# A change to a kernel

A Trainium2 kernel in raw Bass. Each change is traced through the code before it is run; then its result is given, and at the end why.

## The inputs

From the reference program:

~~~python
D_MODEL = 2048
BATCH = 1
SEQ = 256
DEPTH = 1
MIX_WIDTH = D_MODEL
DIFF_WIDTH = MIX_WIDTH // 2
MLA_WIDTH = MIX_WIDTH - DIFF_WIDTH
DIFF_HEAD_DIM = 64
DIFF_V_DIM = 2 * DIFF_HEAD_DIM
DIFF_HEADS = DIFF_WIDTH // DIFF_V_DIM
DIFF_ROT_DIM = DIFF_HEAD_DIM // 4
ROPE_THETA = 500000.0
LAMBDA_INIT_STD = 0.1
MLA_V_DIM = 128
MLA_HEADS = MLA_WIDTH // MLA_V_DIM
MLA_NOPE_DIM = 128
MLA_ROPE_DIM = 64
MLA_ROPE_THETA = 10000.0
Q_LORA_RANK = D_MODEL // 4
KV_LORA_RANK = D_MODEL // 8
D_FF = 4 * D_MODEL
Q_BLOCK = 128
NORM_EPS = 1e-6
N_MOD = 6
DIFF_Q_COLS = DIFF_HEADS * 2 * DIFF_HEAD_DIM
DIFF_K_COLS = DIFF_HEADS * 2 * DIFF_HEAD_DIM
DIFF_V_COLS = DIFF_HEADS * DIFF_V_DIM
IN_COLS = DIFF_Q_COLS + DIFF_K_COLS + DIFF_V_COLS + Q_LORA_RANK + KV_LORA_RANK + MLA_ROPE_DIM
HEAD_DIM = 128
MOBA_HEADS = 8
MOBA_BLOCK = 256
MOBA_TOPK = 3
DSA_HEADS = 8
IDX_HEADS = 16
IDX_DIM = 64
DSA_TOPK_MAX = 256
D_FF_2 = 4 * D_MODEL
ROPE_THETA_2 = 10000.0
Q_CHUNK = 32
RMS_EPS = 1e-6
def setup_inputs(seed=0):
    out = dict(first_inputs(seed))
    for name, value in second_inputs(seed + 1).items():
        if name != "x":
            out[name + "_2"] = value
    return out
def setup_inputs(seed=0):
    import zlib
    import numpy as np
    out = dict(_drawn_inputs(seed))
    spreads = {}
    factors = {'g_norm_mix': 5.476,
     'lambda_q1': 3.966,
     'lambda_k1': 5.527,
     'lambda_q2': 8.0,
     'lambda_k2': 8.0,
     'g_diff_sub': 4.765,
     'g_q_a': 8.0,
     'g_kv_a': 6.742,
     'g_norm_ffn': 2.827,
     'g_pre_mix_2': 2.905,
     'g_post_mix_2': 16.339,
     'g_pre_ffn_2': 49.662,
     'g_post_ffn_2': 89.151}
    for name, (base, spread) in spreads.items():
        noise = np.random.default_rng([zlib.crc32(name.encode()), seed]).standard_normal(out[name].shape)
        drawn = base * np.exp(spread * noise) if base else spread * noise
        out[name] = __import__('jax').numpy.asarray(drawn.astype(out[name].dtype))
    for name, factor in factors.items():
        out[name] = (out[name] * factor).astype(out[name].dtype)
    return out
~~~

## The kernel

This version passes the check below. Parts that the changes do not touch are left out, as marked.

~~~python
from contextlib import ExitStack
import numpy as np
import concourse.bass as bass
from concourse import mybir
ALU = mybir.AluOpType
ACT = mybir.ActivationFunctionType
AX = mybir.AxisListType
F32 = mybir.dt.float32
F32R = mybir.dt.float32r
I32 = mybir.dt.int32
P = 128
D = 2048
S = 256
QT = S // P
KT = D // P
# ... lines 16 to 19 left out
Q_RANK, KV_RANK = D // 4, D // 8
FF = 4 * D
QUARTERS = FF // D
# ... lines 23 to 31 left out
NC = 512
CHUNK = CK * NC
FULL, HALF = KT // CK, KT // CK // 2
RAW, SPLIT = 4, 4
MIDDLE = 4
START = 4
ADA = 2
# ... lines 39 to 44 stand in the diff
              ("qb", 4, 4 * (Q_RANK // P // CK)), ("kvb", 4, 4), ("out1", 8, 4 * FULL), ("ff1", 8 * QUARTERS, 8 * FULL * QUARTERS),
              ("qk2a", 4, 4 * FULL), ("v2a", 2, 2 * FULL), ("qi2", 2, 2 * FULL), ("ki2", 1, FULL),
              ("qk2b", 4, 4 * FULL), ("v2b", 2, 2 * FULL), ("gates", 8, 8 * FULL), ("moba", 4, 4 * HALF), ("dsa", 4, 4 * HALF), ("o2", 4, 4 * FULL),
              ("ff2", 8 * QUARTERS, 8 * FULL * QUARTERS)]
    first, chunk, group = {}, 0, 0
    for name, groups, chunks in phases:
        first[name] = (chunk, group)
        chunk, group = chunk + chunks, group + groups
    first["end"] = (chunk, group)
    return first
def constants():
    def turn(dim, half, width=P):
        m = np.zeros((P, P), np.float32)
        for j in range(P):
            r = j % dim
            if r < half:
                m[j + half, j] = -1.0
            elif r < 2 * half:
                m[j - half, j] = 1.0
# ... lines 64 to 77 left out
    parts = [("ident", np.eye(P)), ("ones", np.ones((P, P))), ("turn64", turn(64, 32)),
# ... lines 79 to 88 left out
    return np.ascontiguousarray(np.concatenate([m for _, m in parts], 1).astype(np.float32)), at
# ... lines 90 to 102 left out
def build(nc, A, out, at):
# ... lines 104 to 108 left out
    w_ada = [flat("w_ada"), flat("w_ada_2")]
# ... lines 110 to 113 left out
    with ctx:
        def sb(name, shape, dt=F32):
            return ctx.enter_context(nc.sbuf_tensor(name, shape, dt))
        def sem(name):
            return ctx.enter_context(nc.semaphore(name))
# ... lines 119 to 129 left out
        silu = sb("silu", [P, 3 * KT])
# ... lines 131 to 138 left out
        with nc.sbuf_tensor("proj", [P, 56, S], F32) as proj:
# ... lines 140 to 142 left out
        ps = ctx.enter_context(nc.psum_tensor("ps", [P, 8, 512], F32))
# ... lines 144 to 146 left out
        ident, ones = const("ident"), const("ones")
# ... lines 148 to 158 left out
        pair_tiles = [[ada_ring[0][:, :], ada_ring[1][:, :]], [work[:, 0, :], work[:, 1, :]],
# ... lines 160 to 178 left out
        DQ, DK, DV, QL, KL, KPE, VM, QN, QR, KN = 0, 8, 16, 24, 28, 52, 24, 32, 40, 44
# ... lines 180 to 184 left out
        consts_landed, x_landed, out_stored = sem("consts_landed"), sem("x_landed"), sem("out_stored")
        raw_landed = [sem(f"raw_landed{i}") for i in range(RAW)]
        start_landed = [sem(f"start_landed{i}") for i in range(START)]
        ada_landed = [sem(f"ada_landed{i}") for i in range(ADA)]
        hi_ready, lo_ready, weights_used = sem("hi_ready"), sem("lo_ready"), sem("weights_used")
        group_out = sem("group_out")
        squared, ff_hi, gate_exp, gate_plus, gated = (sem(n) for n in ("squared", "ff_hi", "gate_exp", "gate_plus", "gated"))
        relued = sem("relued")
        ada_used, acc_cleared, seg_reduced, mod_ready = (sem(n) for n in ("ada_used", "acc_cleared", "seg_reduced", "mod_ready"))
        wide_ready, rows_summed, rows_copied = sem("wide_ready"), sem("rows_summed"), sem("rows_copied")
        SUMMED = {seg: k + 1 for k, seg in enumerate((4, 5, 6, 7, 8, 9, 10, 11))}
        SUM_BANK = {4: 5, 5: 4, 6: 5, 7: 6, 8: 6, 9: 4, 10: 6, 11: 4}
        TURN_BANK = {4: 7, 5: 7, 6: 4, 7: 5, 8: 7, 9: 4, 10: 7, 11: 7}
        SUM_ROWS = {4: proj[:, 8:10, :], 8: proj[:, 48:50, :], 9: work[:, 0, 0:NC], 10: work[:, 0, 0:NC], 11: work[:, 2, 0:NC]}
        SUM_ROWS.update({5 + k: proj[:, 48 + 2 * k:50 + 2 * k, :] for k in range(3)})
        SUM_ROWS = {seg: v if seg in (9, 10, 11) else v.rearrange("p a n -> p (a n)") for seg, v in SUM_ROWS.items()}
        scale_tiles = ([ada_ring[u][:, :] for u in range(2)]
                      + [proj[:, 8 + 4 * k:12 + 4 * k, :].rearrange("p t n -> p (t n)") for k in range(4)])
        scale_landed = [sem(f"scale_landed{i}") for i in range(6)]
        pair_landed = [sem(f"pair_landed{i}") for i in range(PAIRS)]
        vecs_turned, vecs_ready, silu_exp = (sem(n) for n in ("vecs_turned", "vecs_ready", "silu_exp"))
        lam_exp_in, lam_exp, lam_row, lam_spread, lam_ready = (sem(n) for n in ("lam_exp_in", "lam_exp", "lam_row", "lam_spread", "lam_ready"))
        pos_ready, pos_spread, pos_copied, pool_step, angle_ready, sin_ready = (
            sem(n) for n in ("pos_ready", "pos_spread", "pos_copied", "pool_step", "angle_ready", "sin_ready"))
        x_turned, x_ready = sem("x_turned"), sem("x_ready")
        dve_link = sem("dve_link")
        sq_ready, sq_added, sum_spread, normed, n_hi, acts_ready = (
            sem(n) for n in ("sq_ready", "sq_added", "sum_spread", "normed", "n_hi", "acts_ready"))
        mean_ready, root_taken = sem("mean_ready"), sem("root_taken")
        rows_block, turned_block, mods_block = sem("rows_block"), sem("turned_block"), sem("mods_block")
        y_cleared = sem("y_cleared")
        stat_copied = sem("stat_copied")
        stat_ready, stat_read, rs_diagonal, rs_spread = (sem(n) for n in ("stat_ready", "stat_read", "rs_diagonal", "rs_spread"))
        x_updated = sem("x_updated")
        shift_step, shift_roped = sem("shift_step"), sem("shift_roped")
        turned, rope_step, roped, scored, masked, row_max, neg_max, exp_done, inv_sum, second_scaled, probs_ready = (
            sem(n) for n in ("turned", "rope_step", "roped", "scored", "masked", "row_max", "neg_max", "exp_done",
                             "inv_sum", "second_scaled", "probs_ready"))
        p_turned, pT_ready, pv_done, o_stored = (sem(n) for n in ("p_turned", "pT_ready", "pv_done", "o_stored"))
        dn_sq, dn_sum, dn_diagonal, dn_spread, dn_normed, dn_hi = (
            sem(n) for n in ("dn_sq", "dn_sum", "dn_diagonal", "dn_spread", "dn_normed", "dn_hi"))
        o_hi, o_split = sem("o_hi"), sem("o_split")
        wi_turned, wi_copied, ix_scored, ix_relu, ix_summed = (
            sem(n) for n in ("wi_turned", "wi_copied", "ix_scored", "ix_relu", "ix_summed"))
        y_turned, y_copied = sem("y_turned"), sem("y_copied")
        PARTS = {first[p][0] + c: k for p, k in (("kvlat", 2), ("qb", 4), ("ki2", 2)) for c in range(FULL)}
# ... lines 231 to 238 stand in the diff
        KINDS = {"diff": (0, 4), "mla": (4, 2), "moba": (6, 2), "dsa": (8, 2)}
        SCALE = {"diff": DIFF_DH ** -0.5, "mla": (MLA_NOPE + MLA_ROPE) ** -0.5, "moba": P ** -0.5, "dsa": P ** -0.5}
        def mla_banks(i, t):
            b = 4 + 2 * ((i + t) % 2)
# ... lines 243 to 288 left out
        norm_at = {name: i for i, (name, _) in enumerate(NORMS)}
        block = ctx.enter_context(nc.Block())
        @block.sync
        def _(sp):
            def load(dst, src):
                sp.dma_start(dst, src).then_inc(consts_landed, 16)
# ... lines 295 to 305 left out
            sp.dma_start(xtok(), A["x"][0].rearrange("(t p) d -> p t d", p=P)).then_inc(x_landed, 16)
            def start_slot(n, src):
                if n >= START:
                    sp.wait_ge(ada_used, ADA * (n - START + 1))
                sp.dma_start(start_ring[n % START].rearrange("p (t n) -> p t n", n=src.shape[2]), src).then_inc(start_landed[n % START], 16)
            def scale_tile(k):
                start_slot(k, w_ada[0][k * P:(k + 1) * P, D:2 * D].rearrange("(t p) n -> p t n", p=P))
            def shift_tile(b, m):
                rows = w_ada[0][2 * P * m:2 * P * (m + 1), b * 2 * NC:(b + 1) * 2 * NC]
                start_slot(KT + 8 * b + m, rows.rearrange("(t p) n -> p t n", p=P))
            def chunk(n, d, *parts):
                if n >= RAW:
                    sp.wait_ge(lo_ready, n - RAW + 1 + d)
                for dst, src in parts:
# ... lines 320 to 329 stand in the diff
            def scale_half(m):
                k, u, half = m // 2, m % 2, D // ADA
                if m < 2:
                    sp.wait_ge(ada_used, ADA * (4 * KT - 1))
                elif m < 4:
                    sp.wait_ge(scored, 8)
                elif m < 6:
                    sp.wait_ge(pv_done, 4)
                else:
                    sp.wait_ge(ada_used, ADA * 4 * KT + m - 5)
                sp.dma_start(scale_tiles[m % 6], w_ada[0][k * P:(k + 1) * P, 4 * D + u * half:4 * D + (u + 1) * half])\
                    .then_inc(scale_landed[m % 6], 16)
            def slot(n, width=NC):
                return raw[n % RAW][:, 0:CK * width].rearrange("p (t n) -> p t n", n=width)
            def groups(n0, d, w, col, per, t0=0):
                for u in range(2):
                    for c in range(per):
                        n = n0 + u * per + c
                        chunk(n, d, (slot(n), w[:, bass.ds(t0 + CK * c, CK), bass.ds(col + u * NC, NC)]))
            def loop(phase, w, col, pairs, per=FULL):
                n0 = first[phase][0]
                with sp.Fori(0, pairs) as i:
                    groups(n0, i * (2 * per), w, i * (2 * NC) + col, per)
            w = tiled["w_in"]
            def start_chunk(n):
                b, (c, g) = n // PER_BLOCK, block_chunks[n % PER_BLOCK]
                k = 8 * b + CK * c
                chunk(n, 0, (slot(n), w[:, k:k + CK, g * NC:(g + 1) * NC]))
# ... lines 358 to 361 left out
            for j in range(PER_BLOCK):
# ... lines 363 to 367 left out
            for j in range(PER_BLOCK):
                start_chunk(PER_BLOCK + j)
            for c in range(FULL):
                n = FIRST + c
                chunk(n, 0, (slot(n), w[:, CK * c:CK * c + CK, OPEN * NC:(OPEN + 1) * NC]))
            groups(first["v1"][0], 0, w, 4 * NC, FULL)
            for c in range(FULL):
                n = first["qlat"][0] + c
                chunk(n, 0, (slot(n), w[:, CK * c:CK * c + CK, 6 * NC:7 * NC]))
            for c in range(FULL):
                n = first["kvlat"][0] + c
                rows = w[:, CK * c:CK * c + CK, 7 * NC:7 * NC + 320]
# ... lines 380 to 388 left out
            for c in range(4):
                n = first["kvb"][0] + c
                chunk(n, 0, (slot(n), tiled["w_kv_b"][:, :, c * NC:(c + 1) * NC]))
            for p, (g, q, c) in enumerate(OUT1):
                n = first["out1"][0] + p
                chunk(n, 0, (slot(n), tiled["w_out"][:, CK * c:CK * c + CK, q * NC:(q + 1) * NC]))
# ... lines 395 to 419 left out
            for q in range(4):
                sp.wait_ge(y_copied, QT * (q + 1))
                sp.dma_start(out[0][:, q * NC:(q + 1) * NC].rearrange("(t p) n -> p t n", p=P), out_tok[:, :, q * NC:(q + 1) * NC])\
                    .then_inc(out_stored, 16)
            sp.wait_ge(out_stored, 16 * 4)
        N_CONSTS = 16 * (1 + sum(len(r) for r in VEC_ROWS) + 4 + 1)
        @block.gpsimd
        def _(pool):
            step = [0]
            def segment(n0, w, seg):
                half = D // ADA
                def tile(k, d):
                    for u in range(ADA):
                        pool.wait_ge(ada_used, ADA * (k - 1) + u + 1 + d * ADA)
# ... lines 434 to 468 left out
            for s in range(5, 2 * N_MOD):
                if s == 5:
# ... lines 471 to 473 left out
                    pool.wait_ge(ada_used, ADA * KT * 5)
# ... lines 475 to 482 left out
        def _(act):
            def split_chunk(n, d=0):
# ... lines 485 to 487 left out
                if n >= SPLIT:
                    act.wait_ge(weights_used, n - SPLIT + 1 + d)
                nc.scalar.activation(hi[n % SPLIT][:, :], raw[n % RAW][:, :], ACT.Copy).then_inc(hi_ready, 1)
            def group(n, g, per=FULL, d=0, dg=0, kind="plain", up=0, dup=0, tile=None, batches={}, after={}):
                for c in range(per):
                    split_chunk(n + c + SPLIT, d)
                    if c in after:
                        after[c]()
                    if c in batches:
                        index_relu(batches[c])
                if kind == "up":
                    act.wait_ge(acts_ready, split_done["ffn" if up < 4 * QUARTERS else "preffn"])
                    act.wait_ge(squared, up + 1 + dup)
                    nc.scalar.activation(f_acts[:, tile, 0:S], cross[:, :, :], ACT.Copy).then_inc(ff_hi, 1)
                if kind == "gate":
                    act.wait_ge(weights_used, n + per + d)
                    act.wait_ge(group_out, g)
                    nc.scalar.activation(cross[:, :, :], out_banks(g), ACT.Exp, scale=-1.0).then_inc(gate_exp, 1)
# ... lines 506 to 560 left out
            nc.scalar.activation(silu[:, 0:2 * KT], vecs[:, c0:c0 + 2 * KT], ACT.Exp, scale=-1.0).then_inc(silu_exp, 1)
# ... lines 562 to 572 left out
            def copy_rows(seg):
                act.wait_ge(ada_used, ADA * KT * (seg + 1))
                act.wait_ge(turned_block, BLOCKS + 1) if seg == 2 else act.wait_ge(seg_reduced, seg - 2)
                nc.scalar.activation(mod_rows, ps[:, 6, :], ACT.Copy).then_inc(rows_copied, 1)
            def copy_block(i):
                act.wait_ge(ada_used, ADA * (KT + 8 * i))
# ... lines 579 to 588 left out
            for b in range(BLOCKS):
                n0 = PER_BLOCK * b
# ... lines 591 to 595 left out
                act.wait_ge(mods_block, b + 2)
# ... lines 597 to 600 left out
                for j in range(4, PER_BLOCK - (b == 0)):
                    split_chunk(n0 + j)
            for j in range(SPLIT):
                split_chunk(FIRST + j)
            act.wait_ge(angle_ready, 1)
            nc.scalar.activation(tables[:, :, :], tables[:, :, :], ACT.Sin).then_inc(sin_ready, 1)
            group(FIRST, OPEN)
# ... lines 608 to 618 left out
            def diff_store(i):
                act.wait_ge(pv_done, i + 1)
                nc.scalar.activation(proj[:, DQ + 2 * i:DQ + 2 * i + 2, :], ps[:, 7, :].rearrange("p (j n) -> p j n", n=S), ACT.Copy)\
                    .then_inc(o_stored, 1)
            def diff_step(i, extra={}):
                def at_1():
                    if i > 0:
                        diff_store(i - 1)
                    diff_exp(i, 0)
                hooks = {1: at_1, 4: lambda: diff_exp(i, 1), 5: lambda: diff_pT_copy(i, 0), 7: lambda: diff_pT_copy(i, 1)}
                hooks.update(extra)
                return hooks
            def copy_sums(*segs):
                for seg in segs:
                    act.wait_ge(rows_summed, SUMMED[seg])
                    nc.scalar.activation(SUM_ROWS[seg], ps[:, SUM_BANK[seg], :], ACT.Copy).then_inc(rows_copied, 1)
            def query_latent():
# ... lines 636 to 642 stand in the diff
            def key_latent():
                act.wait_ge(group_out, first["qb"][1])
                square("kvlat", 0, proj[:, KL:KL + 2, :])
            def last_diff():
                diff_store(3)
                copy_rows(3)
            def head_squares():
                act.wait_ge(o_stored, 4)
                for h in range(2):
                    nc.scalar.activation(work[:, h, :], proj[:, DQ + 4 * h:DQ + 4 * h + 4, :], ACT.Square).then_inc(dn_sq, 1)
# ... lines 653 to 738 left out
                        group(n0 + (8 * e + u) * FULL, g0 + 8 * e + u, kind="up", up=up0 + 4 * e + u, tile=slice(4 * u, 4 * u + 4),
                              after={} if u else {2: lambda: copy_sums(5, 6, 7)})
# ... lines 741 to 798 left out
        def _(dve):
# ... lines 800 to 811 left out
            def ada(u, n, place, d=0, dcol=None):
                col = n % KT + KT * (n // KT >= N_MOD)
                col = silu[:, bass.ds((d if dcol is None else dcol) + col, 1)]
                part = work[:, bass.ds(place + u, 1), :]
                dve.wait_ge(ada_landed[u], 16 * (n - 5 * KT + 1) + d * 16)
                dve.wait_ge(ada_used, ADA * (n - 1) + u + 1 + d * ADA)
                V.scalar_tensor_tensor(part, ada_ring[u][:, :].unsqueeze(1), col, part, ALU.mult, ALU.add).then_inc(ada_used, 1)
# ... lines 819 to 823 left out
            def finish_row(seg):
                dve.wait_ge(seg_reduced, seg - 1)
                b = VEC["b_ada"] + seg * KT
                V.tensor_tensor(mods[:, seg * KT:(seg + 1) * KT].rearrange("p (j c) -> p j c", c=4),
                                ps[:, TURN_BANK.get(seg, 7), :].rearrange("p (c j n) -> p n j c", c=4, j=4)[:, 0],
                                vecs[:, b:b + KT].rearrange("p (j c) -> p j c", c=4), ALU.add).then_inc(mod_ready, 1)
            def group(n, g, per=FULL, d=0, dg=0, tiles=4, adas=(), out=None, middle=None, batches={}, after={}, out_first=False):
                halves = ADA * len(adas)
                for c in range(per):
                    if not (out_first and c == per - 1):
                        split_chunk(n + c + SPLIT, d)
                    for h in range(c * halves // per, (c + 1) * halves // per):
                        ada(h % ADA, *adas[h // ADA])
                    if middle is not None and c == MIDDLE + 1:
                        middle()
                    if c in after:
                        after[c]()
                    if c - 1 in batches:
                        index_sum(batches[c - 1])
                dve.wait_ge(weights_used, n + per + d)
                out(out_banks(g, tiles))
                if out_first:
                    split_chunk(n + per - 1 + SPLIT, d)
# ... lines 847 to 869 left out
            def down(tile):
                def run(left):
                    V.tensor_tensor(y[:, tile, :], y[:, tile, :], left, ALU.add).then_inc(group_out, 1)
                return run
            def gates(tile, k):
                def run(left):
                    dve.wait_ge(gate_exp, k + 1)
                    V.tensor_scalar(cross[:, :, :], cross[:, :, :], 1.0, None, ALU.add).then_inc(gate_plus, 1)
# ... lines 878 to 884 left out
            def add_gated(tile, other, k):
                def run(left):
# ... lines 887 to 889 left out
                    V.tensor_tensor(proj[:, tile, :], proj[:, tile, :], cross[:, :, :], ALU.add).then_inc(group_out, 1)
# ... lines 891 to 893 left out
            def add_squares(name, q):
                dve.wait_ge(sq_ready, piece0[name] + q + 1)
                if q:
                    if adds0[name] + q > 1:
                        dve.wait_ge(sq_added, adds0[name] + q - 1)
                    V.tensor_tensor(sq_sum, sq_sum, sq_piece[q % 2][:, :, :], ALU.add).then_inc(sq_added, 1)
# ... lines 900 to 903 left out
            def inverse_root(total, share, dst, mean, tmp):
                roots[0] += 1
                V.tensor_scalar(mean, total, share, EPS, ALU.mult, ALU.add).then_inc(mean_ready, 1)
# ... lines 907 to 949 left out
            cos_m, sin_m, cos_d, sin_d = (tables[:, k, :] for k in range(4))
            cos128, sin128, cos64, sin64 = (const(n) for n in ("cos128", "sin128", "cos64", "sin64"))
            ropes = [0]
            def rope(x, cos, sin, bank=4):
                k, n = ropes[0], x.shape[1]
                ropes[0] += 1
                rot = ps[:, bank:bank + (n + 1) // 2, :].rearrange("p b (j n) -> p (b j) n", n=S)[:, 0:n, :]
                dve.wait_ge(turned, k + 1)
                V.tensor_tensor(cross[:, 0:n, :], rot, spread(sin, n), ALU.mult).then_inc(rope_step, 1)
                V.tensor_tensor(x, x, spread(cos, n), ALU.mult).then_inc(rope_step, 1)
                dve.wait_ge(rope_step, 2 * k + 2)
                V.tensor_tensor(x, x, cross[:, 0:n, :], ALU.add).then_inc(roped, 1)
                dve.wait_ge(roped, k + 1)
            shifts = [0]
            def rope_shifted(x, cos, sin, half):
                n = x.shape[1]
                shifts[0] += 1
                for a in range(0, P, 2 * half):
                    low, high = slice(a, a + half), slice(a + half, a + 2 * half)
# ... lines 969 to 974 left out
                V.tensor_tensor(x, x, cross[:, 0:n, :], ALU.add).then_inc(shift_roped, 1)
# ... lines 976 to 982 left out
            V.tensor_reduce(lam_work[0:1, 128:130], lam_work[0:1, 0:128].rearrange("p (a n) -> p a n", a=2), AX.X, ALU.add).then_inc(lam_exp_in, 1)
            dve.wait_ge(silu_exp, 1)
            dve.wait_ge(vecs_ready, 1)
            link(V.tensor_scalar(silu[:, 0:2 * KT], silu[:, 0:2 * KT], 1.0, None, ALU.add))
            link(V.reciprocal(silu[:, 0:2 * KT], silu[:, 0:2 * KT]))
            link(V.tensor_tensor(silu[:, 0:2 * KT], silu[:, 0:2 * KT], vecs[:, VEC["c"]:VEC["c"] + 2 * KT], ALU.mult))
            link(V.tensor_copy(silu[:, 2 * KT:3 * KT], silu[:, KT:2 * KT]))
            V.tensor_copy(silu_wide[:, :, :], silu[:, 0:KT].unsqueeze(2).to_broadcast([P, KT, 32])).then_inc(wide_ready, 1)
            dve.wait_ge(lam_exp, 1)
            link(V.tensor_tensor(lam_work[0:1, 132:133], lam_work[0:1, 131:132], lam_work[0:1, 130:131], ALU.subtract))
            V.tensor_scalar(lam_work[0:1, 133:134], lam_work[0:1, 132:133], -LAMBDA_INIT, None, ALU.add).then_inc(lam_row, 1)
# ... lines 994 to 1000 left out
            def finish_block(i):
# ... lines 1002 to 1004 left out
                if i == 0:
                    ins = V.tensor_tensor(mods[:, at:at + n].rearrange("p (j c) -> p j c", c=4),
                                          ps[:, 6, :].rearrange("p (c j n) -> p n j c", c=4, j=4)[:, 0],
                                          bias.rearrange("p (j c) -> p j c", c=4), ALU.add)
                else:
                    ins = V.tensor_tensor(mods[:, at:at + n], ps[:, 7, 0:n], bias, ALU.add)
                ins.then_inc(mods_block, 1)
                dve.wait_ge(mods_block, i + 1)
# ... lines 1013 to 1019 left out
                        last.then_inc(normed, 1)
            def block_low(b, c):
                dve.wait_ge(n_hi, split0["mix"] + 4 * b + c + 1)
                for t in range(CK * c, CK * c + CK):
                    k = 8 * b + t
# ... lines 1025 to 1030 stand in the diff
            for b in range(BLOCKS):
                n0 = PER_BLOCK * b
                finish_block(b + 1)
                for c in range(4):
                    split_chunk(n0 + c)
# ... lines 1036 to 1051 stand in the diff
                V.tensor_reduce(small[:, t, 0, :], s, AX.X, ALU.max).then_inc(row_max, 1)
                dve.wait_ge(row_max, 2 * i + t + 1)
                V.tensor_scalar(small[:, t, 1, :], small[:, t, 0, :], -SCALE["diff"], None, ALU.mult).then_inc(neg_max, 1)
            def diff_probs(i, t):
                dve.wait_ge(exp_done, 2 * i + t + 1)
# ... lines 1057 to 1064 left out
                for j in (0, 1):
                    last = V.scalar_tensor_tensor(scores[t][:, j, :], scores[t][:, j, :], small[:, t, 0, j:j + 1],
                                                  scores[t][:, j + 2, :], ALU.mult, ALU.add)
                last.then_inc(probs_ready, 1)
            def diff_step(i, extra={}):
                def at_3():
                    if 3 in extra:
                        extra[3]()
                    diff_max(i, 1)
                hooks = {c: f for c, f in extra.items() if c != 3}
                hooks.update({0: lambda: diff_max(i, 0), 2: lambda: diff_probs(i, 0), 3: at_3, 5: lambda: diff_probs(i, 1)})
                return hooks
            def rope_keys(h):
                return lambda: rope(proj[:, DK + 4 + 2 * h:DK + 6 + 2 * h, :], cos_d, sin_d, 7)
            dve.wait_ge(lam_ready, 1)
            n0, g0 = first["v1"]
            group(n0, g0, out=values(vtok(DV)[:, :, 0:NC]), after=diff_step(0, {1: rope_keys(0), 3: rope_keys(1)}))
            group(n0 + FULL, g0 + 1, out=values(vtok(DV)[:, :, NC:2 * NC]), after=diff_step(1, {3: lambda: finish_row(2)}))
            group(*first["qlat"], out=plain(proj[:, QL:QL + 4, :]), after=diff_step(2))
# ... lines 1084 to 1086 left out
            group(*first["kvlat"], tiles=3, out=kv_latent, after=diff_step(3, {
# ... lines 1088 to 1093 left out
            def key_low():
                latent_low("kvlat", 2, kv_norm_tmp, 12)
                rope(proj[:, KPE:KPE + 1, :], cos_m, sin_m, 6)
# ... lines 1097 to 1105 left out
            def head_norm():
                for h in range(2):
                    dve.wait_ge(dn_spread, h + 1)
                    V.scalar_tensor_tensor(work[:, 4 + h, :], proj[:, DQ + 4 * h:DQ + 4 * h + 4, :].rearrange("p j n -> p (j n)"), gain[:, 0:1],
# ... lines 1110 to 1116 left out
            def scale_ada(m):
                n, u = 4 * KT + m // 2, m % 2
                tile, col, part = scale_tiles[m % 6], silu[:, m // 2:m // 2 + 1], work[:, u, :]
                dve.wait_ge(scale_landed[m % 6], 16 * (m // 6 + 1))
                dve.wait_ge(ada_used, ADA * (n - 1) + u + 1)
                if m < 2:
                    V.tensor_scalar(part, tile, col, None, ALU.mult).then_inc(ada_used, 1)
                else:
                    V.scalar_tensor_tensor(part, tile, col, part, ALU.mult, ALU.add).then_inc(ada_used, 1)
# ... lines 1126 to 1167 left out
            def step_max(i, t):
# ... lines 1169 to 1173 left out
                V.tensor_tensor(scores[t][:, :, 0:k], step_banks(i, t).rearrange("p b (j n) -> p (b j) n", n=S)[:, :, 0:k], spread(mask, 4), ALU.add).then_inc(masked, 1)
# ... lines 1175 to 1308 left out
            index = [tables[:, t, :] for t in range(QT)]
            def index_sum(b):
# ... lines 1311 to 1313 left out
                for j in range(4):
# ... lines 1315 to 1317 left out
                    V.scalar_tensor_tensor(score, index_relued[b % 2][:, j, 0:reach(t)], wi[:, t, h:h + 1], score,
                                           ALU.mult, ALU.add).then_inc(ix_summed, 1)
# ... lines 1320 to 1376 left out
            def post_cols(g, seg, k):
                link(V.tensor_tensor(cols[:, k, :], mods[:, seg * KT:(seg + 1) * KT], vecs[:, VEC[g]:VEC[g] + KT], ALU.mult))
# ... lines 1379 to 1384 left out
            def post(name, bank):
                dve.wait_ge(stat_ready, stat_at[name] + 1)
                inverse_root(stat_cols[:, 0:QT], 1.0 / D, tok(0), tok(1), tok(2))
                spread_root(tok(0))
                dve.wait_ge(rs_spread, spreads[0])
                for q in range(4):
                    tile = slice(4 * q, 4 * q + 4)
                    link(V.tensor_tensor(y[:, tile, :], y[:, tile, :], spread(ps[:, bank, 0:S], 4), ALU.mult))
                    V.tensor_tensor(xT[:, tile, :], xT[:, tile, :], y[:, tile, :], ALU.add).then_inc(x_updated, 1)
# ... lines 1394 to 1408 left out
            inverse_root(stat_cols[:, 0:QT], 1.0 / D, tok(0), tok(1), tok(2))
# ... lines 1410 to 1424 left out
            def down_after(q):
                hooks = {4: lambda: scale_piece("postffn", g0 + 8 * e + 4 + q - 1, q - 1, 5)} if q else {}
                if q == 1:
                    hooks[0] = last_segment
                return hooks
            squared_groups("ff2", "postffn", 8 * e + 4, lambda q: (), lambda q: down(slice(4 * q, 4 * q + 4)), down_after)
            scale_piece("postffn", g0 + 8 * e + 7, 3, 5)
            post("postffn", 7)
        LOOP_PAD = 64
        @block.tensor
        def _(pe):
            M = nc.tensor.matmul
            def free(g, dg=0):
                if g >= 2:
                    pe.wait_ge(group_out, g - 1 + dg)
            def product(h, l, right, out, start, stop):
                M(out, h, right[:, 0:S], start=start, stop=False)
                M(out, h, right[:, S:2 * S], start=False, stop=False)
                return M(out, l, right[:, 0:S], start=False, stop=stop)
            def group(n, g, per=FULL, d=0, dg=0, src=acts, tile0=0, width=NC, places=(0, 1, 2, 3), fresh=None, middle=None, batches={},
                      pairs=False, after={}):
                free(g, dg)
                out = out_banks(g)
                for c in range(per):
                    slot = (n + c) % SPLIT
                    pe.wait_ge(lo_ready, n + c + 1 + d)
                    h = hi[slot][:, 0:CK * width].rearrange("p (t n) -> p t n", n=width)
                    l = lo[slot][:, 0:CK * width].rearrange("p (t n) -> p t n", n=width)
                    for t in range(CK):
                        k = CK * c + t
                        if fresh and k in fresh:
                            pe.wait_ge(*fresh[k])
                        for j, at in enumerate(places):
                            js = slice(j * P, min((j + 1) * P, width))
                            last = product(h[:, t, js], l[:, t, js], src[:, tile0 + k, :], out[0:js.stop - js.start, at, :],
                                           k == 0 and at % 2 == 0, k == CK * per - 1 and (at % 2 == 1 or at + 1 not in places))
                    last.then_inc(weights_used, 1)
                    if middle is not None and c == MIDDLE:
                        middle()
                    if c in batches:
                        index_batch(batches[c])
                    if c in after:
                        after[c]()
                    if pairs and n + c in pair_after:
                        pair(pair_after[n + c])
            def normed_pieces(name):
                return {a: (acts_ready, split0[name] + q + 1) for q, (a, b) in enumerate(pieces_of(name))}
            def value_product(out, k, hw, lw, start, stop):
                for t in range(QT):
                    xh, xl = acts[:, k, t * P:(t + 1) * P], acts[:, k, S + t * P:S + (t + 1) * P]
                    M(out(t), xh, hw, start=start, stop=False)
                    M(out(t), xh, lw, start=False, stop=False)
                    last = M(out(t), xl, hw, start=False, stop=stop)
                return last
            def value_group(n, g, middle=None, batches={}, pairs=False, after={}):
                free(g)
                for c in range(FULL):
                    slot = (n + c) % SPLIT
                    pe.wait_ge(lo_ready, n + c + 1)
                    h = hi[slot][:, :].rearrange("p (t n) -> p t n", n=NC)
                    l = lo[slot][:, :].rearrange("p (t n) -> p t n", n=NC)
                    for t in range(CK):
                        k = CK * c + t
                        last = value_product(lambda q: ps[:, 2 * (g % 2) + q, :], k, h[:, t, :], l[:, t, :], k == 0, k == KT - 1)
                    last.then_inc(weights_used, 1)
                    if middle is not None and c == MIDDLE:
                        middle()
                    if c in batches:
                        index_batch(batches[c])
                    if c in after:
                        after[c]()
                    if pairs and n + c in pair_after:
                        pair(pair_after[n + c])
# ... lines 1498 to 1503 left out
            def turn(matrix, x, g, bank=4):
                k, n = turns[0], x.shape[1]
                turns[0] += 1
                if k > 0:
                    pe.wait_ge(roped, k)
# ... lines 1509 to 1513 left out
            def sum_rows(seg, acc):
                pe.wait_ge(ada_used, ADA * KT * (seg + 1))
# ... lines 1516 to 1518 left out
            def turn_sums(*segs, ready=None):
                pe.wait_ge(rows_copied, 2 + SUMMED[segs[-1]])
# ... lines 1521 to 1543 left out
            M(ps[:, 1, 0:S], ones[0:1, :], pos_f, start=True, stop=True).then_inc(pos_spread, 1)
            pe.wait_ge(lam_row, 1)
            M(ps[:, 2, 0:1], ones[0:1, :], lam_work[0:1, 133:134], start=True, stop=True).then_inc(lam_spread, 1)
# ... lines 1547 to 1557 left out
            def scale_tile(k):
                pe.wait_ge(start_landed[k % START], 16 * (k // START + 1))
                for j in range(4):
                    last = M(ps[32 * j:32 * j + 32, 6, :], silu_wide[:, k, :], start_ring[k % START][:, j * NC:(j + 1) * NC],
                             start=k == 0, stop=k == KT - 1)
                last.then_inc(ada_used, ADA)
            def shift_tile(b, m):
                n = KT + 8 * b + m
                pe.wait_ge(start_landed[n % START], 16 * (n // START + 1))
                if b and m == 0:
                    pe.wait_ge(mods_block, 2)
                for j in range(4):
                    last = M(ps[32 * j:32 * j + 32, 7, :], silu_wide[:, 2 * m + j // 2, :], start_ring[n % START][:, j * NC:(j + 1) * NC],
                             start=m == 0, stop=m == 7)
                last.then_inc(ada_used, ADA)
            def turn_block(i):
# ... lines 1574 to 1577 left out
                else:
                    for c in range(8):
                        last = M(ps[:, 7, c:c + 1], block_rows[1][:, c % 4 * P:(c % 4 + 1) * P], const("pick_half")[:, c // 4:c // 4 + 1],
                                 start=c == 0, stop=c == 7)
                last.then_inc(turned_block, 1)
            def start_chunk(n):
                b, (c, g) = n // PER_BLOCK, block_chunks[n % PER_BLOCK]
# ... lines 1585 to 1587 left out
                h = hi[n % SPLIT][:, :].rearrange("p (t n) -> p t n", n=NC)
                l = lo[n % SPLIT][:, :].rearrange("p (t n) -> p t n", n=NC)
# ... lines 1590 to 1595 left out
                last.then_inc(weights_used, 1)
            def turn_rows(seg):
                pe.wait_ge(rows_copied, seg - 1)
                pe.wait_ge(mods_block, BLOCKS + 1) if seg == 2 else pe.wait_ge(mod_ready, seg - 2)
                for c in range(4):
# ... lines 1601 to 1614 stand in the diff
                    spread_sum("mix")
            for m in range(8):
                shift_tile(0, m)
                if m == 1:
                    turn_block(0)
            turn_block(1)
            for j in range(PER_BLOCK):
# ... lines 1622 to 1624 left out
                if j == PER_BLOCK - 2:
                    turn_block(2)
            for n in range(PER_BLOCK, FIRST):
                start_chunk(n)
                if n in pair_after:
                    pair(pair_after[n])
            group(FIRST, OPEN, pairs=True,
                  after={3 * g: lambda g=g: turn("turn_diff", proj[:, DQ + 4 * g:DQ + 4 * g + 4, :], OPEN - 1) for g in range(OPEN)})
            def diff_scores(i, t):
                if t == 0:
                    pe.wait_ge(roped, 3 if i < 2 else 5)
# ... lines 1636 to 1639 left out
                for j in range(4):
                    r, tile = slice(DIFF_DH * (j % 2), DIFF_DH * (j % 2 + 1)), 2 * i + j // 2
                    last = M(ps[:, 4 + j % 2, (j // 2) * S:(j // 2 + 1) * S], proj[r, DQ + tile, t * P:(t + 1) * P], proj[r, DK + tile, :],
# ... lines 1643 to 1650 left out
            def diff_values(i):
                pe.wait_ge(pT_ready, 2 * i + 2)
                pe.wait_ge(group_out, first["v1"][1] + 1 + i // 2)
                for j in range(2):
                    for kt in range(QT):
                        last = M(ps[:, 7, j * S:(j + 1) * S], vtok(DV)[:, kt, (2 * i + j) * P:(2 * i + j + 1) * P], diff_pT[:, kt, j, :],
                                 start=kt == 0, stop=kt == QT - 1)
                last.then_inc(pv_done, 1)
            def diff_step(i, extra={}, free_7=None):
                def at_0():
                    if i > 0:
                        diff_values(i - 1)
                    diff_scores(i, 0)
                def at_3():
                    if 3 in extra:
                        extra[3]()
                    diff_scores(i, 1)
                def at_4():
                    if i > 0:
                        pe.wait_ge(o_stored, i)
                    if free_7:
                        pe.wait_ge(*free_7)
                    diff_turn(i, 0)
                hooks = {c: f for c, f in extra.items() if c != 3}
                hooks.update({0: at_0, 3: at_3, 4: at_4, 6: lambda: diff_turn(i, 1)})
                return hooks
            def turn_keys(h):
                return lambda: turn("turn_diff", proj[:, DK + 4 + 2 * h:DK + 6 + 2 * h, :], first["v1"][1] - 1, 7)
            def rows_2():
                pe.wait_ge(o_stored, 1)
                turn_rows(2)
            def query_sum():
# ... lines 1683 to 1689 stand in the diff
            def key_sum():
                pe.wait_ge(probs_ready, 8)
                spread_sum("kvlat", 5)
            def key_turn():
                pe.wait_ge(rows_copied, 2)
                turn("turn64", proj[:, KPE:KPE + 1, :], first["qb"][1] - 1, 6)
            def head_sums():
                for h in range(2):
                    pe.wait_ge(dn_sq, h + 1)
                    for c in range(HEADS * QT // 2):
                        at = h * HEADS * QT // 2 + c
                        last = M(ps[:, 4, at:at + 1], work[:, h, c * P:(c + 1) * P], ones[:, 0:1], start=True, stop=True)
# ... lines 1702 to 1705 left out
            def head_spread():
                pe.wait_ge(mod_ready, 2)
                pe.wait_ge(roped, 6)
                for h in range(2):
                    pe.wait_ge(dn_diagonal, h + 1)
                    for b in range(2):
                        last = M(ps[:, 4 + 2 * h + b, :], ones, work[:, 2 + h, b * 512:(b + 1) * 512], start=True, stop=True)
# ... lines 1713 to 1720 left out
            for c in range(4):
                free(g0 + c)
                slot = (n0 + c) % SPLIT
# ... lines 1724 to 1730 left out
                for q in range(QT):
                    o = out[:, 2 + q, :].rearrange("p (h n) -> p h n", n=P)
                    for t in range(2):
                        xh, xl = acts[:, 12 + t, q * P:(q + 1) * P], acts[:, 12 + t, S + q * P:S + (q + 1) * P]
                        M(o, xh, h[:, t, :, 1, :], start=t == 0, stop=False)
                        M(o, xh, l[:, t, :, 1, :], start=False, stop=False)
                        last = M(o, xl, h[:, t, :, 1, :], start=False, stop=t == 1)
# ... lines 1738 to 1742 left out
            def piece_stats(name, q):
                pe.wait_ge(sq_ready, piece0[name] + q + 1)
                for j in range(4):
                    left = pair_wide[:, 4 * q + j, :] if name == "final" else ones[:, 0:32]
                    last = M(ps[32 * j:32 * j + 32, 4, 0:S], left, stat_piece[q][:, j, :], start=q == 0, stop=q == 3)
# ... lines 1748 to 1785 left out
            pe.wait_ge(roped, 7)
# ... lines 1787 to 1814 left out
            def step_scores(i, t):
                if i == 0:
                    pe.wait_ge(shift_roped, 8 + 2 + 1)
                    pe.wait_ge(ix_relu, BATCHES)
                    if t:
                        pe.wait_ge(rows_copied, 2 + SUMMED[9])
# ... lines 1821 to 1855 left out
            def spread_root(out):
                spreads[0] += 1
                pe.wait_ge(rs_diagonal, spreads[0])
                M(out, ones, diagonal.rearrange("p t n -> p (t n)"), start=True, stop=True).then_inc(rs_spread, 1)
# ... lines 1860 to 1896 left out
            def index_batch(b):
# ... lines 1898 to 1902 left out
                for j in range(4):
# ... lines 1904 to 1906 left out
                    last = M(ps[:, 6 + j % 2, at:at + reach(t)], proj[r, QI + h // 2, t * P:(t + 1) * P], tables[r, 3, 0:reach(t)],
                             start=True, stop=True)
                last.then_inc(ix_scored, 1)
            def rotated_groups(phase, phase_v, q0, fresh=None, start=None, batches=lambda g: {}, after={}):
# ... lines 1911 to 1915 left out
                for u in range(2):
                    value_group(n1 + FULL * u, g1 + u, batches=batches(4 + u))
# ... lines 1918 to 1945 left out
            sum_rows(10, 2)
            for q in range(4):
                piece_stats("preffn", q)
                if q == 0:
                    turn_sums(10)
            gather_stats("preffn")
            spread_root(ps[:, 5, S:2 * S])
            for _ in range(2 * LOOP_PAD):
                pe.wait_ge(consts_landed, N_CONSTS)
            feed_forward("ff2", "preffn", lambda q: {4: lambda: piece_stats("postffn", q - 1)} if q
                         else {3: lambda: sum_rows(11, 0), 6: lambda: turn_sums(11)})
            piece_stats("postffn", 3)
            gather_stats("postffn")
            spread_root(ps[:, 7, 0:S])
            for q in range(4):
# ... lines 1961 to 1965 left out
_INS = ["x", "c", "positions", "w_ada", "b_ada", "g_norm_mix", "w_in", "lambda_q1", "lambda_k1", "lambda_q2", "lambda_k2",
# ... lines 1967 to 1969 left out
def kernel(**inputs):
# ... lines 1971 to 1980 left out
    out = nc.dram_tensor("out", (1, S, D), F32, kind="ExternalOutput").ap()
# ... lines 1982 to 1984 left out
~~~

## The check

Each version is built for the chip and then run in the instruction-level simulator with its race detector on. The run must end, and the outputs must be finite and agree with the reference within bounds. A version can fail by a data race, a semaphore race, a deadlock, NaN or inf, wrong values, a read of memory that it has not written, or a refusal by the build. The simulator fills memory that was never written with NaN and refuses most reads of bytes that still belong to an earlier tile.

## Change 1, to the kernel above

~~~diff
--- before.py
+++ after.py
@@ -39,6 +39,9 @@
 OPEN = 3
 BLOCKS = 2
 PAIRS, EARLY, LEAD = 3, 2, 3
+HALVES = 14
+MOVED = HALVES // ADA
+RING = 3
 N_MOD = 6
 def plan():
     phases = [("qk1", 4, 4 * FULL), ("v1", 2, 2 * FULL), ("qlat", 1, FULL), ("kvlat", 1, FULL),
@@ -231,8 +234,13 @@
         FIRST = OPEN * FULL
         PER_BLOCK = FIRST // BLOCKS
         block_chunks = [(c, g) for c in range(FULL // BLOCKS) for g in range(OPEN)]
-        pair_after = {(PER_BLOCK + 5 * p // 4 if p < KT else FIRST + 12 + 26 * (p - KT) // 15): p for p in range(2 * KT)}
+        pair_after = {(PER_BLOCK + 20 * p // 8 if p < KT - MOVED else 37 + 25 * (p - KT + MOVED) // 15): p for p in range(2 * KT - MOVED)}
         tile_after = {j: j - 2 for j in range(2, 10)}
+        half_lo = (16, 17, 18, 19, 20, 21, 22, 23, 24, 29, 30, 32, 33, 35)
+        half_sum = [proj[:, 16 + 4 * u:20 + 4 * u, :].rearrange("p t n -> p (t n)") for u in range(ADA)]
+        half_tiles = [proj[:, 24 + 4 * i:28 + 4 * i, :].rearrange("p t n -> p (t n)") for i in range(RING)]
+        half_landed = [sem(f"half_landed{i}") for i in range(RING)]
+        half_used = sem("half_used")
         def landed(n):
             return 16 * sum(PARTS.get(m, 1) for m in range(n % RAW, n + 1, RAW))
         PLACE = (0, 2, 1, 3)
@@ -320,10 +328,21 @@
                     sp.dma_start(dst, src).then_inc(raw_landed[n % RAW], 16)
                 if n - LEAD in pair_after and pair_after[n - LEAD] >= EARLY:
                     ada_pair(pair_after[n - LEAD])
+                if n - 1 in half_lo:
+                    ada_half(half_lo.index(n - 1))
+            def ada_half(h):
+                k, u, half = h // ADA, h % ADA, D // ADA
+                if h < RING:
+                    sp.wait_ge(ada_used, ADA * 2 * KT)
+                else:
+                    sp.wait_ge(half_used, h - RING + 1)
+                sp.dma_start(half_tiles[h % RING], w_ada[0][k * P:(k + 1) * P, 2 * D + u * half:2 * D + (u + 1) * half])\
+                    .then_inc(half_landed[h % RING], 16)
             def ada_pair(p):
                 if p >= PAIRS - 1:
-                    sp.wait_ge(ada_used, ADA * (2 * KT + p - PAIRS + 1))
-                seg, k, half = 2 + p // KT, p % KT, D // ADA
+                    last = p - PAIRS + 1
+                    sp.wait_ge(ada_used, ADA * (2 * KT + last + (MOVED if last > KT - MOVED else 0)))
+                seg, k, half = 2 + (p + MOVED) // KT, (p + MOVED) % KT, D // ADA
                 for u in range(2):
                     sp.dma_start(pair_tiles[p % PAIRS][u], w_ada[0][k * P:(k + 1) * P, seg * D + u * half:seg * D + (u + 1) * half])\
                         .then_inc(pair_landed[p % PAIRS], 16)
@@ -636,7 +655,7 @@
                 act.wait_ge(group_out, first["kvlat"][1])
                 square("qlat", 0, proj[:, QL:QL + 4, :])
             n0, g0 = first["v1"]
-            group(n0, g0, after=diff_step(0, {0: lambda: copy_rows(2)}))
+            group(n0, g0, after=diff_step(0, {2: lambda: copy_rows(2)}))
             group(n0 + FULL, g0 + 1, after=diff_step(1))
             group(*first["qlat"], after=diff_step(2))
             group(*first["kvlat"], after=diff_step(3, {0: query_latent, 3: norm_root, 6: lambda: norm_split("qlat", 8)}))
@@ -1025,6 +1044,15 @@
                     last = V.scalar_tensor_tensor(acts[:, k, S:2 * S], block_tmp[:, t, :], mod(0, k),
                                                   acts[:, k, 0:S].bitcast(F32), ALU.add, ALU.subtract)
                 last.then_inc(acts_ready, 1)
+            def ada_half(h):
+                u = h % ADA
+                tile, col, part = half_tiles[h % RING], silu[:, h // ADA:h // ADA + 1], half_sum[u]
+                dve.wait_ge(half_landed[h % RING], 16 * (h // RING + 1))
+                if h < ADA:
+                    V.tensor_scalar(part, tile, col, None, ALU.mult).then_inc(half_used, 1)
+                else:
+                    dve.wait_ge(half_used, h - 1)
+                    V.scalar_tensor_tensor(part, tile, col, part, ALU.mult, ALU.add).then_inc(half_used, 1)
             finish_block(0)
             scale_cols(0, "g_norm_mix", 1)
             block_normed(0)
@@ -1036,16 +1064,25 @@
                     block_low(b, c)
                 for j in range(4, PER_BLOCK):
                     split_chunk(n0 + j)
+                    if n0 + j in half_lo:
+                        ada_half(half_lo.index(n0 + j))
                     if b == 0 and j == 7:
                         block_normed(1)
             split_chunk(FIRST)
+            ada_half(half_lo.index(FIRST))
             for g in range(OPEN):
                 split_chunk(FIRST + g + 1)
                 dve.wait_ge(weights_used, FIRST - OPEN + g + 1)
                 plain(proj[:, DQ + 4 * g:DQ + 4 * g + 4, :])(ps[:, 2 * g:2 * g + 2, :].rearrange("p b (j n) -> p (b j) n", n=S))
             dve.wait_ge(sin_ready, 1)
+            def rope_or_half(c):
+                if c % 3 == 0:
+                    g = c // 3
+                    rope(proj[:, DQ + 4 * g:DQ + 4 * g + 4, :], cos_d, sin_d)
+                if FIRST + SPLIT + c in half_lo:
+                    ada_half(half_lo.index(FIRST + SPLIT + c))
             group(FIRST, OPEN, out=plain(proj[:, DQ + 4 * OPEN:DQ + 4 * OPEN + 4, :]),
-                  after={3 * g: lambda g=g: rope(proj[:, DQ + 4 * g:DQ + 4 * g + 4, :], cos_d, sin_d) for g in range(OPEN)})
+                  after={c: lambda c=c: rope_or_half(c) for c in range(FULL)})
             def diff_max(i, t):
                 dve.wait_ge(scored, 2 * i + t + 1)
                 s = ps[:, 4:6, :].rearrange("p b (j n) -> p (b j) n", n=S)
@@ -1601,14 +1638,21 @@
                     last = nc.tensor.transpose(ps[:, 7, c * P:(c + 1) * P], mod_rows[:, c * P:(c + 1) * P], ident)
                 last.then_inc(seg_reduced, 1)
             def pair(p):
-                seg, k = 2 + p // KT, p % KT
+                seg, k = 2 + (p + MOVED) // KT, (p + MOVED) % KT
                 pe.wait_ge(pair_landed[p % PAIRS], 32 * (p // PAIRS + 1))
+                if p == 0:
+                    pe.wait_ge(mods_block, BLOCKS + 1)
                 if k == 0:
-                    pe.wait_ge(mods_block, BLOCKS + 1) if seg == 2 else pe.wait_ge(rows_copied, seg - 2)
+                    pe.wait_ge(rows_copied, seg - 2)
                 for j in range(4):
                     last = M(ps[32 * j:32 * j + 32, 6, :], silu_wide[:, k, :],
-                             pair_tiles[p % PAIRS][j // 2][:, (j % 2) * NC:(j % 2 + 1) * NC], start=k == 0, stop=k == KT - 1)
+                             pair_tiles[p % PAIRS][j // 2][:, (j % 2) * NC:(j % 2 + 1) * NC], start=p == 0 or k == 0, stop=seg == 3 and k == KT - 1)
                 last.then_inc(ada_used, ADA)
+            def sum_halves():
+                pe.wait_ge(half_used, HALVES)
+                for j in range(4):
+                    last = M(ps[32 * j:32 * j + 32, 6, :], ones[:, 0:32], half_sum[j // 2][:, (j % 2) * NC:(j % 2 + 1) * NC], start=False, stop=True)
+                last.then_inc(ada_used, HALVES)
             for k in range(KT):
                 scale_tile(k)
                 if k == 6:
@@ -1683,7 +1727,7 @@
                 pe.wait_ge(o_stored, 3)
                 spread_sum("qlat", 7)
             n0, g0 = first["v1"]
-            value_group(n0, g0, pairs=True, after=diff_step(0, {1: turn_keys(0), 3: turn_keys(1)}, (roped, 5)))
+            value_group(n0, g0, pairs=True, after=diff_step(0, {1: turn_keys(0), 2: sum_halves, 3: turn_keys(1)}, (roped, 5)))
             value_group(n0 + FULL, g0 + 1, pairs=True, after=diff_step(1, {2: rows_2}, (mod_ready, 1)))
             group(*first["qlat"], pairs=True, after=diff_step(2))
             group(*first["kvlat"], width=384, places=(0, 1, 2), pairs=True, after=diff_step(3, {2: query_sum}, (mean_ready, 2)))
~~~

### Trace

1. Hunks in diff order.
 - Constants `HALVES=14`, `MOVED=7`, `RING=3`.
 - New `pair_after`, `half_lo`, `half_sum` (proj 16..23), `half_tiles` (proj 24..35), three `half_landed` semaphores and `half_used`.
 - SP: `ada_half` is issued from `chunk`; `ada_pair` gets a new threshold and a new seg/k.
 - ACT: `copy_rows(2)` moves from hook 0 to hook 2.
 - DVE: `ada_half` after chosen splits; the rope hooks become `rope_or_half`.
 - PE: `pair` gets shifted seg/k and start/stop flags; `sum_halves` writes bank 6 and adds 14 to `ada_used`.
 - PE: `sum_halves` becomes hook 2 of the first v1 group.

2. Numbers. KT=16. FULL=8 and CK=2 fit `MIDDLE = 4`, hook 7 and the two-tile chunks. So FIRST=24, PER_BLOCK=12, and the chunks are qk1 0..31, v1 32..47, qlat 48..55, kvlat 56..63, qb 64..71. Pairs number 32-7=25. p=0..8 are seg 2, k=7..15, after chunks 12,14,17,19,22,24,27,29,32. p=9..24 are seg 3, k=0..15, after 37,38,40,...,60,62. No key repeats.

3. Is each moved slice summed once? Halves h=0..13 load rows k=h//2=0..6 at column 2*D+u*1024, and DVE scales by `silu[:, h//ADA]`. `half_sum[u]` has 4*256=1024 columns, and PE picks `half_sum[j//2]` at `(j%2)*NC`, the same split that `pair_tiles` uses. `ones[:, 0:32]` sums over partitions into 32 equal rows. The arithmetic is complete.

4. Are the accumulation flags in bank 6 sound? p=0 has start=True in each of four quadrants, p=1..8 have start False and stop False, and `sum_halves` has start=False, stop=True. p=9 (k=0) restarts and p=24 stops. The Trainium skill's PSUM page says a `first_mm` clears the bits of its bank and quadrant, so one start per quadrant is right. Printed v1 work uses banks 0..3, 4..5 and 7. p=9 waits `rows_copied` 1, so the restart cannot overtake `copy_rows(2)`.

5. Halves' ring. `half_lo` has 9+5=14 entries. DVE reaches h0..h7 after splits 16..23, h8 after `split_chunk(FIRST)`, and h9..h13 at c=1,2,4,5,7 (chunks 29,30,32,33,35). Load h≥3 waits `half_used` ≥ h-2, meaning half h-3 is used: h3 needs 1, h13 needs 11. The landed thresholds 16*(h//3+1) have one load in flight per semaphore. For part reuse, h waits `half_used` ≥ h-1, so h-2 has completed, as a same-engine read-after-write needs.

6. Could SP and DVE block each other? h0 is issued after chunk 17, which needs lo_ready 14, while DVE waits after split 16. h9 comes after chunk 30 (lo_ready 27), with DVE at split 29. h13 comes after chunk 36 (lo_ready 33), with DVE at split 35. Pairs loaded by then need only much earlier pairs. PE at chunk 34 waits `half_used` 14, which DVE reaches before v1. ACT at hook 2 waits for 96, which PE gives in that same trip. No cycle is seen.

7. Overwrite of proj 16..23. DVE writes v1 outputs after weights_used 40. `sum_halves` issues at chunk 34, and matmuls complete in order, so its reads are over. The first halves wait `ada_used` 64, which covers every start tile. Where `block_tmp` and `xtok` lie is left out, so nothing is concluded there.

8. Counts of `ada_used`. Start tiles give 64, nine pairs 82, `sum_halves` 96 = ADA*KT*3, and sixteen pairs 128 = ADA*KT*4. In `ada_pair`, last=9 (p=11) waits 82, so p=8 is done. last=10 waits 64+20+14=98, so p=9 is done. Both are right.

9. Who else relies on the pair ring? `scale_half` is unchanged: for m<2 it does `sp.wait_ge(ada_used, ADA * (4 * KT - 1))`, which is 126, then loads `scale_tiles[m]`, which is `ada_ring[0]` or `ada_ring[1]`. `pair_tiles[0]` is also `ada_ring[0], ada_ring[1]`. Before the change the last pair was p=31, slot 31%3=1 (`work[:, 0]`, `work[:, 1]`), and p=30 was slot 0. At 126 p=30 was done, so `ada_ring` was free.

10. Now the last pair is p=24, slot 24%3=0, which is `ada_ring`. At 126 the pairs through p=23 are done (64+14+48=126). Pair 24's matmuls, which bring 128, may still be waiting or reading. The wait is thus one pair short for the new slot, and a DMA may overwrite `ada_ring` under PE.

11. Does another wait close it? Pair 24 is loaded at SP chunk 65 and read by PE after chunk 62. `lo_ready` orders SP after that read only once a split needs weights_used 64: split 67, hence SP's chunk 71. The call sites of `scale_half(0)` and `scale_half(1)` are left out, near the qb loads. The exact 126 threshold only makes sense for calls near the last pair's load. DVE's own wait of 127 guards `work`, not the DMA's write. The pair's `pair_landed[0]` is waited on by PE, not by SP before this DMA, so even DMA against DMA on `ada_ring` is unordered there.

12. Weighing. The halves, flags and counts close. The fault is the ring phase: 32 pairs became 25, so the last pair's slot moved from 1 to 0, while `scale_half` still releases `ada_ring` at 126. The forecast is a race between the m=0/m=1 DMA writes and pair 24's reads. The race detector would see it ahead of any wrong value. The remaining doubt is the unseen call sites and the placement of `block_tmp`.

Verdict before the run: it fails with a data race (chance of passing: 13 in 100).

### Result

The version failed with a data race.

~~~text
RaceCondition: Single-core race (core 0)
WRITE(ada_ring0) without proper synchronization with prior op WRITE(ada_ring0) that updates pair_landed0 to 272, but this WRITE only waited on pair_landed0 >= 256. Both are SDMA packets (numbered per (queue, engine) ring, over the whole run, in the order their producers registered them): prior is packets on HWDGE queue of SP (qSPDynamicHW) engines 0,1,2,3,4,5,6,7,8,9,10,11,12,13,14,15 (#195 on engine 0); current is packets on HWDGE queue of SP (qSPDynamicHW) engines 0,1,2,3,4,5,6,7,8,9,10,11,12,13,14,15 (#213 on engine 0): same ring (engine 0), but no packet from #195 up to (not including) #21 [cut]
Prior Instruction I-374 :  SP DMACopy wait:S[ada_used]>=122 out=[dt.float32@ada_ring0_set:[[1024, 128], [1, 1024]]] in=[dt.float32@in_w_ada_set+23599104:[[12288, 128], [1, 1024]]] queue=qSPDynamicHW mode=Copy oob_is_err=True cce_op=AluOpType.bypass single_packet=False ant_dge_precooked=True  update:S[pair_landed0]+=16
Current Instruction I-397 :  SP DMACopy wait:S[ada_used]>=126 out=[dt.float32@ada_ring0_set:[[1024, 128], [1, 1024]]] in=[dt.float32@in_w_ada_set+8192:[[12288, 128], [1, 1024]]] queue=qSPDynamicHW mode=Copy oob_is_err=True cce_op=AluOpType.bypass single_packet=False ant_dge_precooked=True  update:S[scale_landed0]+=16
~~~

## Trying a fix

Step 10 found it. I-374 is pair 24's load (wait 122, `pair_landed0` 272); I-397 is `scale_half(0)` waiting 126. The message is cut after the ring note. The release must await pair 24: 128, for `m < 2`, both halves. No second such threshold is printed.

~~~diff
--- before.py
+++ after.py
@@ -350,5 +350,5 @@
                 k, u, half = m // 2, m % 2, D // ADA
                 if m < 2:
-                    sp.wait_ge(ada_used, ADA * (4 * KT - 1))
+                    sp.wait_ge(ada_used, ADA * 4 * KT)
                 elif m < 4:
                     sp.wait_ge(scored, 8)
~~~

At 128 pair 24's matmuls are complete, and they waited for `pair_landed0` 288, so both the DMA write and the reads precede the new load. The risk is a stall: PE's hook 6 likely needs splits through chunk 65, and that chunk is loaded before pair 24, so no cycle appears. Left-out users of the third pair slot, whose last pair also moved, remain the main doubt. Chance of passing: 84 in 100.

The patched version passed the check.

The run confirms that waiting for 128 clears the reported race and that the feared stall does not occur; the patched version was not run on a chip. The patch cures the fault and keeps change 1 whole. SP now holds the first two scale loads, and whatever it issues after them, until pair 24's matmuls are done. Moving the left-out call sites may be another cure, untried here: by step 11, calls after chunk 71 are ordered too. The forecast's worry about hook 6 and third-slot users rested on left-out lines.

## Why change 1 failed

A wait on a count frees a buffer only if reaching that count means that the buffer's last use is over, unless something else orders that use. By the Trainium skill's DMA page, sharing a queue does not order two writes, so a wait has to. Before change 1 the last pair, p=31, used slot 1, and p=30 was the last in slot 0, so the old threshold covered it. A chip is exposed too: the weights could be overwritten before PE reads them.

The trace in hindsight. Steps 9 and 10 decided it, and both hold. Step 12 put pair 24's reads first; the message reports the pair of DMA writes that step 11 also named, and one missing wait stands behind both. The failing run settles that the unseen call sites add no closing order, and the patched version's pass settles that the longer wait closes no cycle. Step 11's guess about where those calls sit rested on left-out lines. The definition of CK is left out too, and step 2 inferred its value from printed uses; step 7 left the placement of `block_tmp` and `xtok` open.

To carry over. When a change alters how many items pass through a ring, recompute which item is the last in each slot, and check that every later user of those tiles is ordered after that item's use.
